# A change to a kernel

A Trainium2 kernel in Tile. Each change is traced through the code before it is run; then its result is given, and at the end why.

## The inputs

From the reference program:

~~~python
D_MODEL = 1024
BATCH = 1
SEQ = 256
DEPTH = 2
CONV_WIDTH = D_MODEL
CONV_TAPS = 3
RWKV_HEAD_DIM = 64
RWKV_WIDTH = D_MODEL
RWKV_HEADS = RWKV_WIDTH // RWKV_HEAD_DIM
RWKV_DECAY_LORA = max(32, int(round(1.8 * D_MODEL ** 0.5 / 32)) * 32)
RWKV_AAA_LORA = max(32, int(round(1.8 * D_MODEL ** 0.5 / 32)) * 32)
RWKV_MV_LORA = max(32, int(round(1.3 * D_MODEL ** 0.5 / 32)) * 32)
RWKV_GATE_LORA = max(32, int(round(0.6 * D_MODEL ** 0.8 / 32)) * 32)
RWKV_GN_EPS = 1e-5 * RWKV_HEAD_DIM
RWKV_COLS = 3 * RWKV_WIDTH + RWKV_DECAY_LORA + RWKV_AAA_LORA + RWKV_GATE_LORA
DILATED_GROUPS = ((128, 1), (512, 4), (2048, 16))
N_DIL_GROUPS = len(DILATED_GROUPS)
ATTN_HEADS_PER_GROUP = 8
ATTN_HEAD_DIM = 64
ATTN_WIDTH = N_DIL_GROUPS * ATTN_HEADS_PER_GROUP * ATTN_HEAD_DIM
ATTN_OUT_WIDTH = ATTN_HEADS_PER_GROUP * ATTN_HEAD_DIM
ATTN_BLOCK = 128
ROT_DIM = ATTN_HEAD_DIM // 4
ROPE_THETA = 500000.0
N_EXPERTS = 16
N_EXPERT_GROUPS = 4
TOP_K = 2
LN_EPS = 1e-5
~~~

The reference program's inputs, by name, type and shape:

~~~text
x: float32 [1, 256, 1024]
positions: int32 [1, 256]
ln_in_g: float32 [1024]
ln_in_b: float32 [1024]
w_in: float32 [2, 1024, 14112]
conv_w: float32 [2, 3, 1024]
rwkv_mu: float32 [2, 3360]
rwkv_w0: float32 [2, 1024]
rwkv_w2: float32 [2, 64, 1024]
rwkv_a0: float32 [2, 1024]
rwkv_a2: float32 [2, 64, 1024]
rwkv_g2: float32 [2, 160, 1024]
rwkv_v0: float32 [1, 1024]
rwkv_v1: float32 [1, 1024, 32]
rwkv_v2: float32 [1, 32, 1024]
rwkv_k_k: float32 [2, 1024]
rwkv_k_a: float32 [2, 1024]
rwkv_r_k: float32 [2, 16, 64]
rwkv_lnx_g: float32 [2, 1024]
rwkv_lnx_b: float32 [2, 1024]
p_a: float32 [2, 1024, 1024]
p_b: float32 [2, 1024, 1024]
p_c: float32 [2, 512, 1024]
w_o: float32 [2, 1024, 1024]
ln1_g: float32 [2, 1024]
ln1_b: float32 [2, 1024]
w_router: float32 [1024, 16]
router_bias: float32 [16]
w_gate: float32 [2, 16, 1024, 512]
w_up: float32 [2, 16, 1024, 512]
w_down: float32 [2, 16, 512, 1024]
ln2_g: float32 [2, 1024]
ln2_b: float32 [2, 1024]
~~~

## The kernel

This version passes the check below. Parts that the changes do not touch are left out, as marked.

~~~python
import math
import numpy as np
import concourse.bass as bass
import concourse.tile as tile
from concourse import mybir
F32 = mybir.dt.float32
F32R = mybir.dt.float32r
I32 = mybir.dt.int32
AF = mybir.ActivationFunctionType
ALU = mybir.AluOpType
AX = mybir.AxisListType
PSUM = bass.MemoryType.PSUM
D = 1024
S = 256
DEPTH = 2
KC = D // 128
NE = 16
CAP = 64
ALPHA = (2 * DEPTH) ** 0.25
LN_EPS = 1e-5
GN_EPS = 1e-5 * 64
C_DECAY = math.exp(-0.5)
GROUPS = ((128, 1), (512, 4), (2048, 16))
NEG = -1e30
FAR = 10000.0
O_GATE, O_CONV, O_RWKV, O_ATTN = 0, 3072, 6144, 9504
def _cm(v):
    return np.ascontiguousarray(v.reshape(-1, 128).T)
def _constants():
    p = np.arange(128)
    t = np.arange(64)
    out = {}
    out["ident"] = np.eye(128)
    scanm = np.ones((128, 512))
    scanm[:, ::64] = 0.0
# ... lines 36 to 43 left out
    out["eye32"] = (s == t).astype(np.float64)
    t = np.arange(64)
    out["blk"] = (p[:, None] // 64 == p[None] // 64).astype(np.float64)
    out["tri"] = (p[:, None] < p[None]).astype(np.float64)
    out["ones"] = np.ones((128, 128))
    am = []
    for window, d in GROUPS:
        i = (128 + p)[:, None]
        j = np.arange(256)[None]
        ok = (j <= i) & ((i - j) % d == 0) & (i - j <= window)
        am.append(np.where(ok, 0.0, NEG))
    out["amask"] = np.concatenate(am, axis=1)
    out["place"] = np.broadcast_to(t[None] - FAR, (128, 64))
    inv = np.float32(500000.0) ** (-np.arange(0, 16, 2, dtype=np.float32) / np.float32(16))
    rot = np.zeros((4, 32))
    rot[0::2, :8] = -inv
# ... lines 60 to 64 left out
    for k, v in out.items():
        i = int(k in mixer)
        off[k] = (i, sum(c.shape[1] for c in cols[i]), v.shape[1])
        cols[i].append(v.astype(np.float32))
    return off, [np.ascontiguousarray(np.concatenate(c, axis=1)) for c in cols]
_PCOLS = [("mu_r", 8), ("mu_k", 8), ("mu_v", 8), ("mu_l", 3), ("k_a", 8), ("w0", 8), ("a0", 8), ("v0", 8), ("k_k", 8),
          ("r_k", 8), ("lnx_g", 8), ("lnx_b", 8), ("conv", 24), ("lx_g", 8), ("lx_b", 8), ("l1_g", 8), ("l1_b", 8)]
_POFF = {}
# ... lines 73 to 76 left out
NPC = _n
NDV = _POFF["k_k"]
NPAR = 2 * NPC + KC * NE + NE
STAGES = [[(name, j) for stages in o for name, js in [stages.split()] for j in map(int, js)] for o in (
    ("wave 0", "conv 0123", "wave 1", "attn 0", "wave 2", "attn 1", "wave 3", "p_a 012", "p_c 0", "p_a 3", "p_c 123"),
    ("wave 0", "conv 012", "wave 1", "attn 0", "conv 3", "wave 2", "attn 1", "wave 3", "p_a 0123", "p_c 0123"))]
def _order(l):
    q = [0, 256, 512, 768]
    def wave(j):
        return [("w_in", O_RWKV + i * 1024 + 256 * j, 0) for i in range(3)]
    def attn(hh):
        return [("w_in", O_ATTN + i * 1536 + g * 512 + hh * 256, int(i == 2)) for g in range(3) for i in range(3)]
    def under(name, j):
        i = 0 if name == "p_a" else 2
        return [("w_in", O_GATE + i * 1024 + 256 * j, 0), (name, 256 * j, 1 if name == "p_c" else 0)]
# ... lines 92 to 129 left out
    def tiles(w, c, rows):
        k = w.shape[0] // 128
        t = w[:, c:c + 256].reshape(k, 128, 256).transpose(1, 0, 2)
        if rows:
            return [t[:, o:o + 4].reshape(128, 1024) for o in range(0, k, 4)]
        return [t[:, :, o:o + 128].reshape(128, 1024) for o in (0, 128)]
# ... lines 136 to 141 left out
        src = {n: f[n][l] for n in ("p_a", "p_b", "p_c", "w_o")}
        src["w_in"] = w
        wm.append(np.stack([t for n, c, rows in _order(l) for t in tiles(src[n], c, rows)]))
# ... lines 145 to 149 left out
    lo = np.zeros((DEPTH, 4, 128, 4, 256), np.float32)
# ... lines 151 to 176 left out
N4, N2, NG, NP, NZ, NSM, NSS, AHEAD, AHEAD_M, AHEAD_E, SPLIT, NM, NT = 31, 19, 6, 2, 1, 12, 2, 5, 22, 41, 2, 15, 16
AH = 4
LAG = ((0, 3, 1, 0, 1, 5, 0, 0, 0, 0, 1, 0), (1, 3, 0, 0, 0, 5, 1, 0, 2, 3, 1, 2))
class Net:
    def __init__(self, tc, ap, out, dbg=None):
        self.tc, self.nc, self.ap, self.out, self.dbg = tc, tc.nc, ap, out, dbg
        self.n = 0
    def _t(self, tag, bufs, shape, dt, name, pool=None):
        self.n += 1
        return (pool or self.sb).tile(list(shape), dt, tag=tag, bufs=bufs, name=f"{name}_{self.n}")
    def pair(self, shape, name, dt=F32):
        return [self.t4(shape, name, dt) for _ in range(2)]
    def t4(self, shape, name, dt=F32):
        return self._t("t4", N4, shape, dt, name)
    def t2(self, shape, name, dt=F32):
        return self._t("t2", N2, shape, dt, name, self.wk)
    def tg(self, shape, name, dt=F32):
        return self._t("tg", NG, shape, dt, name)
    def tp(self, shape, name):
        return self._t("tp", NP, shape, F32, name, self.wk)
    def tz(self, shape, name):
        return self._t("tz", NZ, shape, F32, name, self.wk)
    def sm(self, shape, name, dt=F32):
        return self._t("sm", NSM, shape, dt, name)
    def bank(self, name):
        self.n += 1
        return self.ps.tile([128, 512], F32, tag="b", bufs=8, name=f"{name}_{self.n}")
    def show(self, name, ap):
        if self.dbg is not None and name in self.dbg:
            for i in range(2):
                self.nc.sync.dma_start(self.dbg[name][:, i, :], ap[i])
    def c(self, name):
        i, o, w = self.coff[name]
        if i:
            return self.cstm[:, o:o + w]
        return self.cst[:, o - 128:o - 128 + w] if o else self.ident
    def pcol(self, t, l, name, j=0, w=1):
        o = l * (NDV if t is self.dv else NPC) + _POFF[name] + j
        return t[:, o:o + w]
# ... lines 216 to 229 left out
    def norm_params(self, i):
        g = self.t4([128, D], "ng")
        b = self.t4([128, D], "nb")
        n = self.ap["norms"]
        self.nc.sync.dma_start(g, n[2 * i:2 * i + 1, :].to_broadcast([128, D]))
        self.nc.sync.dma_start(b, n[2 * i + 1:2 * i + 2, :].to_broadcast([128, D]))
        return g, b
    def norm_scale(self, st, early=None):
        nc = self.nc
        mv = self.sm([128, 2, 2], "mv")
        for i in range(2):
            nc.vector.bn_aggr(mv[:, i, :], st[:, i, :, :])
        v = self.sm([128, 2], "v")
        nc.vector.tensor_scalar(v, mv[:, :, 1], LN_EPS, None, op0=ALU.add)
        if early is not None:
            early(mv)
        r = self.rsqrt(v, "ln", "nr")
        nm = self._t("nr", 4, [128, 2], F32, "nm")
        nc.vector.scalar_tensor_tensor(nm, mv[:, :, 0], -1.0, r, op0=ALU.mult, op1=ALU.mult)
        return r, nm, mv
    def to_cm(self, src):
        for pr in range(KC // 2):
            ps = self.bank("tr")
            for cc in range(2):
                for i in range(2):
                    self.nc.tensor.transpose(ps[:, cc * 256 + i * 128:cc * 256 + i * 128 + 128],
                                             src[i][:, (2 * pr + cc) * 128:(2 * pr + cc) * 128 + 128], self.c("ident"))
            yield pr, ps.rearrange("p (c t) -> p c t", c=2)
    def hilo(self, hi, lo, src, eng=None):
        r = self.nc.scalar.copy(hi, src)
        (eng or self.nc.vector).tensor_tensor(lo, src, hi.bitcast(F32), op=ALU.subtract)
        return r
    def warm(self, t, n=1):
        w = min(t.shape[1], 256)
        for _ in range(n):
            self.tc.keep_in_program_order(self.nc.tensor.matmul(self.wb[:, 0:256].rearrange("p (a b) -> p a b", b=w), self.c("ident"),
                                                                t[:, 0:w].unsqueeze(1).to_broadcast([128, 256 // w, w]), start=True, stop=True))
    def load(self, i):
        s, _, parts = self.plan[i]
        if self.mo is not None and not parts and len(self.inmo) < NM and (self.ahead == AHEAD or len(self.inmo) * NT <= self.int4 * NM):
            t = self._t("mo", NM, [128, s.shape[1]], F32, "mo", self.mo)
            self.inmo.add(i)
        else:
            t = self.t4([128, s.shape[1]], "raw")
            self.int4 += 1
        self.nc.sync.dma_start(t, s)
        self.loaded[i] = t
    def load_ahead(self, i, n):
        for j in range(i, min(n + self.ahead, len(self.plan))):
            if j not in self.loaded and (j < n + AHEAD or not self.plan[j][2]):
                self.load(j)
    def raw(self, i):
        self.load_ahead(i, i + 1)
        if self.mo is not None and self.ahead == AHEAD:
            j = next(j for j in range(i, len(self.plan)) if not self.plan[j][2])
            while j in self.loaded:
                j += 1
            if len(self.inmo) < NM:
                self.load(j)
        t = self.loaded[i].rearrange("p (k n) -> p k n", k=self.plan[i][1])
        self.loaded[i] = None
        if i in self.inmo:
            self.inmo.remove(i)
        else:
            self.int4 -= 1
        return t
    def next_raw(self):
        self.asked += 1
        return self.raw(self.asked - 1)
    def open_pool(self, name):
        p = self.tc.tile_pool(name=name, bufs=1)
        return p, p.__enter__()
    def split_ahead(self, eng=None, n=SPLIT + 1):
        r = []
        i = self.asked
        while i < len(self.plan) and not self.plan[i][2]:
            i += 1
        while len(self.pre) < n and i + len(self.pre) < len(self.plan) and self.plan[i + len(self.pre)][2]:
            w = self.raw(i + len(self.pre))
            hi = self.t4(w.shape, "wh", F32R)
            lo = self.t4(w.shape, "wl", F32R)
            r.append(self.hilo(hi, lo, w, eng))
            self.pre.append((hi, lo))
        return r
    def next_parts(self):
        self.split_ahead()
        self.asked += 1
        return self.pre.pop(0)
    def mm3(self, out, lh, ll, rh, rl, first, last):
        nc = self.nc
        nc.tensor.matmul(out, lh, rh, start=first, stop=False)
        nc.tensor.matmul(out, lh, rl, start=False, stop=False)
        nc.tensor.matmul(out, ll, rh, start=False, stop=last)
    def dense_w(self, x, tiles=((0, 128), (0, 128))):
        xh, xl = x
        ps = self.bank("dw")
        for c in range(2):
            if len(tiles[c]) == 0:
                continue
            o, m = tiles[c]
            if o == 0:
                wh, wl = self.next_parts()
            k = wh.shape[1]
            for kk in range(k):
                self.mm3(ps[:m, c * 256:c * 256 + 256], wh[:, kk, o:o + m], wl[:, kk, o:o + m],
                         xh[kk // 4][:, kk % 4, :], xl[kk // 4][:, kk % 4, :], kk == 0, kk == k - 1)
                if kk % 4 == 3:
                    self.pump()
        return ps
    def dense_t(self, x):
        xh, xl = x
        ps = [self.bank("dt") for _ in range(2)]
        for hf in range(2):
            wh, wl = self.next_parts()
            for i in range(2):
                t = slice(128 * i, 128 * i + 128)
                for kk in range(4):
                    self.mm3(ps[i][:, 0:256], xh[hf][:, kk, t], xl[hf][:, kk, t], wh[:, kk, :], wl[:, kk, :],
                             hf + kk == 0, hf + kk == 4)
                self.pump()
        return ps
    def pump(self):
        for g in list(self.chains):
            try:
                next(g)
            except StopIteration:
                self.chains.remove(g)
    def drain_attention(self):
        while any(g.__name__ == "attention" for g in self.chains):
            self.pump()
    def drain(self):
        while self.chains:
            self.pump()
    def shift(self, ps, l, mu, j, dst, m=128, nch=2):
        nc = self.nc
        for c in range(nch):
            z = ps[:m, c * 256:c * 256 + 256]
            d = dst[:m, c, :]
            nc.scalar.activation(d, z, AF.Identity, scale=self.pcol(self.dv, l, mu, j + c)[:m])
            nc.vector.scalar_tensor_tensor(d[:, 1:], z[:, 0:255], self.pcol(self.par, l, mu, j + c)[:m], d[:, 1:],
                                           op0=ALU.mult, op1=ALU.add)
    def sig(self, t):
        self.nc.vector.tensor_scalar(t, t, 0.5, 0.5, op0=ALU.mult, op1=ALU.add)
    def wave(self, l, w, r, k, v, lo, low, vf, yb):
# ... lines 374 to 376 left out
        lo, v2 = lo
# ... lines 378 to 390 left out
        for _ in range(LAG[l][0]):
            yield
        ps = self.bank("pw")
# ... lines 394 to 414 left out
        P = self.tp([128, 8, 65], "P")
# ... lines 416 to 462 left out
        def ch(t):
            return t.rearrange("p j (c2 par t) -> p (j c2) par t", par=2, t=64)
# ... lines 465 to 475 left out
        PC = self.sm([128, 2, 4, 2], "PC")
# ... lines 477 to 491 left out
                nc.tensor.transpose(tv[:, (c2 * 2 + j) * 128:(c2 * 2 + j) * 128 + 128], v[:, j, c2 * 128:c2 * 128 + 128], self.c("ident"))
# ... lines 493 to 495 left out
        UV = [self.t2([128, 2, 2, 2, 64], f"UV{p}") for p in range(2)]
# ... lines 497 to 502 left out
        for _ in range(LAG[l][1]):
            yield
        Z = self.tz([128, 2, 2, 4, 128], "Z")
# ... lines 506 to 522 left out
        XE = self.t2([128, 2, 8, 32], "XE")
        X, E = XE[:, 0], XE[:, 1]
        Zx = Z.rearrange("p q j (c2 par) t -> p (q j c2) (par t)", par=2)
        def strict(u, a, b):
            o = (1 - u) * 128 + u * 64
            return Zx[64 * u + a:64 * u + a + 32, :, o + b:o + b + 32]
        TF = self.t2([128, 8, 64], "TF")
        nv = n2.rearrange("p q j c -> p (q j c)")
        def scaled(d, u, a, b):
            h = slice(64 * u + a, 64 * u + a + 32)
            nc.vector.tensor_tensor(d[h], strict(u, a, b), nv[h].unsqueeze(2).to_broadcast([32, 8, 32]), op=ALU.mult)
# ... lines 534 to 541 left out
                nc.tensor.transpose(tb[:, c * 128:c * 128 + 128], bk[:, j, c, :], self.c("ident"))
            nc.scalar.copy(bkT[:, j, :, :].rearrange("p c t -> p (c t)"), tb)
        yield
        for _ in range(LAG[l][2]):
            yield
        TT = self.t2([128, 2, 8, 32], "TT")
        T, Tt = TT[:, 0], TT[:, 1]
        WW = self.t2([128, 2, 8, 32], "W")
        lev = self.c("lev")
        def bc(a):
            return a.unsqueeze(1).to_broadcast([128, 8, 32])
        def flat(a):
            return a.rearrange("p i t -> p (i t)")
        def below(lv):
            nc.vector.tensor_tensor(E, X, bc(lev[:, 32 * lv:32 * lv + 32]), op=ALU.mult)
        def prod(lhs, rhs, name):
            b = self.bank(name)
            for i in range(8):
                for h in range(4):
                    hs = slice(32 * h, 32 * h + 32)
                    nc.tensor.matmul(b[hs, i * 32:i * 32 + 32], lhs[hs, i, :], rhs[hs, i, :], start=True, stop=True, tile_position=(32 * h, 32 * h))
            return b[:, 0:256].rearrange("p (i t) -> p i t", t=32)
# ... lines 564 to 571 left out
        for lv in range(1, 5):
            W = WW[:, lv % 2]
# ... lines 574 to 587 left out
        bv = b[:, 0:256].rearrange("p (i t) -> p i t", t=32)
# ... lines 589 to 593 left out
        W = WW[:, 1]
# ... lines 595 to 601 left out
        bv = b[:, 0:256].rearrange("p (i t) -> p i t", t=32)
# ... lines 603 to 611 left out
        for _ in range(LAG[l][3]):
# ... lines 613 to 616 left out
        for c in range(4):
# ... lines 618 to 628 left out
            G = self.t2([128, 2, 64], "G")
# ... lines 630 to 665 left out
        for _ in range(LAG[l][4]):
            yield
        y8 = y.rearrange("p a b c t -> p (a b c) t")
        sm = self.sm([128, 8], "gs")
        nc.vector.tensor_reduce(sm, y8, axis=AX.X, op=ALU.add)
        nc.vector.tensor_scalar(sm, sm, -1.0 / 64, None, op0=ALU.mult)
        nc.vector.tensor_tensor(y8, y8, sm.unsqueeze(2).to_broadcast([128, 8, 64]), op=ALU.add)
# ... lines 673 to 679 left out
        nc.vector.tensor_tensor(y8, y8, rs.unsqueeze(2).to_broadcast([128, 8, 64]), op=ALU.mult)
        for _ in range(LAG[l][5]):
# ... lines 682 to 684 left out
            nc.tensor.transpose(yt[:, c * 128:c * 128 + 128], y[:, c // 2, c % 2].rearrange("p q t -> p (q t)"), self.c("ident"))
# ... lines 686 to 694 left out
    def router_tables(self):
        nc = self.nc
        self.gw, self.gsum = [], []
        for l in range(DEPTH):
            gw = self.const.tile([128, KC, NE], F32, name=f"gw{l}")
# ... lines 700 to 708 left out
            gsum = self.const.tile([128, 2, NE], F32, name=f"gsum{l}")
# ... lines 710 to 712 left out
    def rope_tables(self):
        nc = self.nc
        pos = self.t2([128, S], "pos", I32)
        nc.sync.dma_start(pos, self.ap["pos"].to_broadcast([128, S]))
        a = self.t2([128, S], "ang")
        nc.vector.tensor_copy(a, pos)
# ... lines 719 to 728 left out
        self.sin = self.const.tile([128, S], F32, name="sin")
        self.cos = self.const.tile([128, S], F32, name="cos")
        nc.scalar.activation(self.sin, a, AF.Sin)
        nc.scalar.activation(m, a, AF.Sin, scale=0.5)
        nc.vector.tensor_tensor(m, m, m, op=ALU.mult)
        nc.vector.tensor_scalar(self.cos, m, -2.0, 1.0, op0=ALU.mult, op1=ALU.add)
    def attention(self, l, hh, g, q, k, v, st, yc):
        nc = self.nc
        for _ in range(LAG[l][6]):
            yield
        T = []
        for t, name in ((q, "qT"), (k, "kT")):
            tmp = self.t2([128, 2, S], "rt")
            for o in range(4):
                d, e = slice(32 * o, 32 * o + 32), slice(32 * (o ^ 1), 32 * (o ^ 1) + 32)
                nc.scalar.copy(tmp[d], t[e])
                yield
            nc.vector.tensor_tensor(tmp, tmp, self.sin.unsqueeze(1).to_broadcast([128, 2, S]), op=ALU.mult)
            nc.vector.tensor_tensor(t, t, self.cos.unsqueeze(1).to_broadcast([128, 2, S]), op=ALU.mult)
            nc.vector.tensor_tensor(t, t, tmp, op=ALU.add)
            T.append(t)
            yield
        for _ in range(LAG[l][7]):
            yield
        qT, kT = T
        s0 = self.t2([128, 2, 2, 128], "s0")
        s1 = self.t4([128, 2, 2, 256], "s1")
        mx = self.sm([128, 2, 2, 2], "mx")
        am = self.c("amask")
        for qb in range(2):
            nk = 128 * (qb + 1)
            s = (s0, s1)[qb]
            b = [self.bank("sc") for _ in range(2)]
            for hp in range(2):
                for e in range(2):
                    he = slice(64 * e, 64 * e + 64)
                    nc.tensor.matmul(b[e][:, hp * nk:hp * nk + nk], qT[he, hp, qb * 128:qb * 128 + 128], kT[he, hp, 0:nk], start=True, stop=True)
            yield
            o = g * 256 + 128 - qb * 128
            for e in range(2):
                nc.vector.tensor_tensor(s[:, e, :, :], b[e][:, 0:2 * nk].rearrange("p (h t) -> p h t", h=2),
                                        am[:, o:o + nk].unsqueeze(1).to_broadcast([128, 2, nk]), op=ALU.add)
                if e == 0:
                    yield
            yield
            nc.vector.tensor_reduce(mx[:, qb].rearrange("p hp e -> p e hp"), s, axis=AX.X, op=ALU.max)
        for _ in range(LAG[l][8]):
            yield
        nm = self.sm([128, 8], "nmx")
        m8 = mx.rearrange("p a b c -> p (a b c)")
        nc.vector.tensor_scalar(nm, m8, -0.125, None, op0=ALU.mult)
        if g:
            acc, den0, nm0 = st[-1]
            nc.vector.tensor_tensor(nm, nm0, nm, op=ALU.min)
            al = self.sm([128, 8], "al")
            nc.vector.tensor_tensor(al, nm, nm0, op=ALU.subtract)
            nc.scalar.activation(al, al, AF.Exp)
        den = self.sm([128, 8], "den")
        for qb in range(2):
            s = (s0, s1)[qb]
            for hp in range(2):
                for e in range(2):
                    i = qb * 4 + hp * 2 + e
                    nc.scalar.activation(s[:, e, hp, :], s[:, e, hp, :], AF.Exp, bias=nm[:, i:i + 1], scale=0.125, accum_out=den[:, i:i + 1])
            yield
        for _ in range(LAG[l][9]):
            yield
        pts = []
        for qb in range(2):
            s = (s0, s1)[qb]
            for kb in range(qb + 1):
                b = self.bank("pt")
                for hp in range(2):
                    for e in range(2):
                        o = (hp * 2 + e) * 128
                        nc.tensor.transpose(b[:, o:o + 128], s[:, e, hp, kb * 128:kb * 128 + 128], self.c("ident"))
                t = self.t2([128, 4, 128], "PT")
                nc.scalar.copy(t.rearrange("p a b -> p (a b)"), b)
                pts.append(t)
                yield
        for _ in range(LAG[l][10]):
            yield
        o = self.bank("o")
        for qb in range(2):
            for hp in range(2):
                for kb in range(qb + 1):
                    for e in range(2):
                        h = 2 * hp + e
                        nc.tensor.matmul(o[64 * e:64 * e + 64, hp * 256 + qb * 128:hp * 256 + qb * 128 + 128], v[:, kb, h * 64:h * 64 + 64],
                                         pts[qb + kb][:, h, :], start=(kb == 0), stop=(kb == qb))
        yield
        t = self.t2([128, 2, 256], "oc")
        nc.scalar.copy(t.rearrange("p a b -> p (a b)"), o)
        yield
        o = self.bank("o")
        for qb in range(2):
            for hp in range(2):
                nc.tensor.transpose(o[:, qb * 256 + hp * 128:qb * 256 + hp * 128 + 128], t[:, hp, qb * 128:qb * 128 + 128], self.c("ident"))
        yield
        ov = o.rearrange("p (a t) -> p a t", t=64)
        def bc(a):
            return a.unsqueeze(2).to_broadcast([128, 8, 64])
        if g == 0:
            acc = self.t2([128, 8, 64], "acc")
            nc.vector.tensor_copy(acc, ov)
            st.append((acc, den, nm))
        else:
            dn = self.sm([128, 8], "dn")
            nc.vector.tensor_tensor(dn, den0, al, op=ALU.mult)
            nc.vector.tensor_tensor(den, dn, den, op=ALU.add)
            nc.vector.tensor_tensor(acc, acc, bc(al), op=ALU.mult)
            nc.vector.tensor_tensor(acc, acc, ov, op=ALU.add)
            st.append((acc, den, nm))
        yield
        if g == 2:
            acc, dn, _ = st[-1]
            rd = self.sm([128, 8], "rd")
            nc.vector.reciprocal(rd, dn)
            nc.vector.tensor_tensor(acc, acc, bc(rd), op=ALU.mult)
            yield
            for _ in range(LAG[l][11]):
                yield
            b = self.bank("ya")
            for cc in range(2):
                for i in range(2):
                    nc.tensor.transpose(b[:, cc * 256 + i * 128:cc * 256 + i * 128 + 128],
                                        acc[:, i * 4 + cc * 2:i * 4 + cc * 2 + 2, :].rearrange("p h t -> p (h t)"), self.c("ident"))
            yield
            hi, lo = yc
            bv = b.rearrange("p (c t) -> p c t", c=2)
            self.hilo(hi[0][:, 2 * hh:2 * hh + 2, :], lo[0][:, 2 * hh:2 * hh + 2, :], bv)
            yield
    def mixer(self, l, h, vf):
        nc = self.nc
        self.ahead = AHEAD
        wk, self.wk = self.open_pool(f"wk{l}")
        self.cstm = self._t("tm", 1, self.ap["cstm"].shape, F32, "cstm", self.wk)
        src, (r, nm, mv) = h
        self.wb = self.bank("warm")
        self.warm(self.ident, 0)
        self.warm(mv.rearrange("p i n -> p (i n)"), 0 if l else 4)
        h = self.pair([128, D], "h")
        for hf in range(2):
            o = slice(512 * hf, 512 * hf + 512)
            nc.scalar.activation(h[0][:, o], src[0][hf], AF.Identity, bias=nm[:, 0:1], scale=r[:, 0:1])
            nc.vector.tensor_scalar(h[1][:, o], src[1][hf], r[:, 1:2], nm[:, 1:2], op0=ALU.mult, op1=ALU.add)
        if l == 0:
            first = self.split_ahead(nc.gpsimd, 1)
        x = (self.pair([128, 4, S], "xh", F32R), self.pair([128, 4, S], "xl", F32R))
        import contextlib
        with self.tc.issue_after(first[0].ins) if l == 0 else contextlib.nullcontext():
            for pr, ps in self.to_cm(h):
                o = slice(2 * pr % 4, 2 * pr % 4 + 2)
                t = self.t2([128, 2, 256], "xc")
                for c in range(2):
                    g, b = self.pcol(self.par, l, "lx_g", 2 * pr + c), self.pcol(self.par, l, "lx_b", 2 * pr + c)
                    if c:
                        nc.vector.tensor_scalar(t[:, c, :], ps[:, c, :], g, b, op0=ALU.mult, op1=ALU.add)
                    else:
                        nc.scalar.activation(t[:, c, :], ps[:, c, :], AF.Identity, bias=b, scale=g)
                self.hilo(x[0][pr // 2][:, o, :], x[1][pr // 2][:, o, :], t)
        self.warm(nm, 1 if l else 4)
        lA = self.t2([128, 2, 256], "lA")
        ps = self.dense_w(x, ((0, 128), (0, 128)))
# ... lines 893 to 898 left out
        def lows():
# ... lines 900 to 927 left out
            for i, t in enumerate((xs, xv)[:l + 1]):
                nc.scalar.copy(t, xt[:, i, :])
            yield
            for i, t in enumerate((xs, xv)[:l + 1]):
                nc.vector.tensor_tensor(t[64:96], xt[64:96, i, :], t[64:96].bitcast(F32), op=ALU.subtract)
        self.chains.append(lows())
        low = xh, xl, xg, xs, xv
        self.tc.keep_in_program_order(nc.sync.dma_start(self.cstm, self.ap["cstm"]))
        yb = self.pair([128, 4, S], "yb")
        def wave(w):
            lo = self.t4([128, 4, 256], "lo")
            nc.sync.dma_start(lo.rearrange("p a b -> p (a b)"), self.ap["lo"][l, w])
            if l:
                v2 = self.t2([128, 256], "v2")
                nc.sync.dma_start(v2, self.ap["lov"][w])
            rkv = []
            for i, mu in enumerate(("mu_r", "mu_k", "mu_v")):
                ps = self.dense_w(x)
                d = self.t2([128, 2, 256], "rkv"[i])
                self.shift(ps, l, mu, 2 * w, d)
                if i == 2 and l == 0:
                    nc.sync.dma_start(vf[:, 2 * w:2 * w + 2, :], d)
                rkv.append(d)
            if self.serial:
                self.drain()
            self.chains.append(self.wave(l, w, *rkv, (lo, v2 if l else None), low, vf, yb))
        def attn(hh, yc):
            st = []
            for g in range(3):
                qkv = []
                for i in range(3):
                    t = self.t2([128, 2, 256], "qkv"[i])
                    if i < 2:
                        nc.scalar.copy(t, two(self.dense_w(x)))
                    else:
                        ps = self.dense_t(x)
                        for ii in range(2):
                            nc.scalar.copy(t[:, ii, :], ps[ii][:, 0:256])
                    qkv.append(t)
                if self.serial:
                    self.drain()
                self.chains.append(self.attention(l, hh, g, *qkv, st, yc))
        def two(ps):
            return ps.rearrange("p (c t) -> p c t", c=2)
        def gate():
            ps = self.dense_w(x)
            t = self.tg([128, 2, 256], "gate")
            nc.scalar.activation(t, two(ps), AF.Tanh, scale=0.5)
            return t
        def under(t, ps, m):
            nc.vector.scalar_tensor_tensor(t, t, 1.0, two(ps), op0=ALU.add, op1=ALU.mult)
            if m is not None:
                nc.vector.tensor_tensor(t, m, t, op=ALU.add)
            return t
# ... lines 982 to 984 left out
        def conv(j):
            ps = self.dense_w(x)
            tc_ = self.t2([128, 2, 256], "tc")
            nc.scalar.copy(tc_, two(ps))
            ps = self.dense_w(x)
            t = self.tp([128, 2, 258], "tcv")
            nc.gpsimd.memset(t[:, :, 0:2], 0.0)
            nc.vector.tensor_tensor(t[:, :, 2:258], two(ps), tc_, op=ALU.mult)
            a = self.t2([128, 2, 256], "cv")
# ... lines 994 to 1047 left out
        st = self.sm([128, 2, 4, 6], "st")
# ... lines 1049 to 1074 left out
        def centred(mv):
            for i in range(2):
                nc.vector.scalar_tensor_tensor(lg[:, i, :], gsum[:, 0, :], mv[:, i, 0:1], lb[i][:, 0:NE], op0=ALU.mult, op1=ALU.subtract)
        r, nm, _ = self.norm_scale(st, centred)
# ... lines 1079 to 1081 left out
    def moe(self, l, u, r, nm, lg):
# ... lines 1083 to 1087 left out
        def s16(n):
            return self.sm([128, 2, NE], n)
        def s2(n):
            return self.sm([128, 2], n)
        def b16(a):
            return a.unsqueeze(2).to_broadcast([128, 2, NE])
        V = nc.vector
# ... lines 1095 to 1097 left out
        sm = s2("sm")
# ... lines 1099 to 1104 left out
        def before(a, n, name):
            d = self._t("sq", 2, [128, n, 4, 4], F32, name)
            V.tensor_tensor(d, a.unsqueeze(2).to_broadcast([128, n, 4, 4]), a.unsqueeze(3).to_broadcast([128, n, 4, 4]), op=ALU.subtract)
            d16 = d.rearrange("p n a b -> p n (a b)")
            V.tensor_tensor(d16, d16, self.c("before").unsqueeze(1).to_broadcast([128, n, 16]), op=ALU.is_gt)
            c = self.sm([128, n, 4], name)
            V.tensor_reduce(c, d, axis=AX.X, op=ALU.add)
            return c
# ... lines 1113 to 1134 left out
        def places(g):
            o = self.tg([128, 2, 4, 64], "O", F32R)
            e = slice(4 * g, 4 * g + 4)
            for i in range(2):
                last_o[0] = V.tensor_tensor(o[:, i], io, rr[:, i, e].unsqueeze(2).to_broadcast([128, 4, 64]), op=ALU.is_equal)
            return o
# ... lines 1141 to 1149 left out
        V.tensor_reduce(sm, comb, axis=AX.X, op=ALU.add)
        V.reciprocal(sm, sm)
        V.tensor_scalar(sm, sm, 0.5, None, op0=ALU.mult)
        V.tensor_tensor(comb, comb, b16(sm), op=ALU.mult)
# ... lines 1154 to 1168 left out
        acc = [[self.bank("acc") for _ in range(2)] for _ in range(2)]
        def gather(O, b, k, kks=range(2), parts=range(2)):
            for kk in kks:
                for part in parts:
                    for i in range(2):
                        nc.tensor.matmul(b[:, kk * 256:kk * 256 + 256], us[part][i][:, (k + kk) * 128:(k + kk) * 128 + 128],
                                         O[:, i].rearrange("p e t -> p (e t)"), start=(kk + part + i == 0), stop=(part + i == 2), skip_group_check=True)
        ends = [None, None]
        def gathered(xg, b, k):
            for kk in range(2):
                d = xg[k // 4][:, (k + kk) % 4, :, :].rearrange("p a t -> p (a t)")
                sc, bi = self.pcol(self.par, l, "l1_g", k + kk), self.pcol(self.par, l, "l1_b", k + kk)
                if kk:
                    ends[1] = V.tensor_scalar(d, b[:, 256:512], sc, bi, op0=ALU.mult, op1=ALU.add)
                else:
                    ends[0] = nc.scalar.activation(d, b[:, 0:256], AF.Identity, bias=bi, scale=sc)
        def rows(O, p, pp, ot, cs):
            n = 2 * NE
            b = self.bank("ot")
            for i in range(2):
                o = O[:, i, 2 * pp:2 * pp + 2, :].rearrange("p e t -> p (e t)")
                nc.tensor.matmul(b[:, 128 * i:128 * i + 128 + n], o, pick[:, n * (1 - i):n * (1 - i) + 128 + n], start=(i == 0), stop=(i == 1), skip_group_check=True)
            V.tensor_copy(ot[:, pp, :].rearrange("p (a t) -> p a t", a=2), b[:, 0:256 + 2 * n].rearrange("p (a t) -> p a t", a=2)[:, :, 0:128])
            for e in range(2):
                h = slice(64 * e, 64 * e + 64)
                w = b[h, 128:128 + n].rearrange("p (a e) -> p e a", a=2)[:, 2 * p + 2 * pp + e, :]
                V.tensor_reduce(cs[h, pp:pp + 1], w, axis=AX.X, op=ALU.add)
        def back(p, hf, ot, yy, pin=False):
            for i in range(2):
                for y in yy:
                    m = nc.tensor.matmul(acc[i][hf], ot[:, p % 2, i * 128:i * 128 + 128], y, start=(p == 0 and y is yy[0]),
                                         stop=(p == NE // 2 - 1 and y is yy[1]))
                    if pin:
                        self.tc.keep_in_program_order(m)
        st = self.sm([128, 2, 2, 6], "st")
        def stats(hf):
            for i in range(2):
                V.bn_stats(st[:, i, hf, :], acc[i][hf])
# ... lines 1207 to 1214 left out
        def alpha(hf):
            for part in us:
                for i in range(2):
                    self.tc.keep_in_program_order(nc.tensor.matmul(acc[i][hf], pick[:, 2 * NE:2 * NE + 128],
                                                                   part[i][:, hf * 512:hf * 512 + 512], start=False, stop=False))
        for p in range(NE // 2):
# ... lines 1221 to 1260 left out
            if more:
# ... lines 1262 to 1265 left out
                gather(nxt, bg[1], kg + 2, (0,))
            else:
                alpha(p % 2)
            b = self.bank("ht")
            for k in range(4):
                nc.tensor.transpose(b[:, k * 128:k * 128 + 128], t[:, k * 128:k * 128 + 128], self.c("ident"))
            ht = self.tg([128, 4, 128], "hT")
            nc.scalar.copy(ht.rearrange("p a b -> p (a b)"), b)
            if more:
                gather(nxt, bg[1], kg + 2, (1,))
                gathered(xn, bg[1], kg + 2)
            else:
                back(*late, True)
            if p == NE // 2 - 5:
                gb = self.norm_params(1 + 2 * l)
            yy = []
            for hf in range(2):
                b = self.bank("db")
                for k in range(4):
                    if k % 2 == 0:
                        raw = [self.next_raw() for _ in range(2)]
                    if p == NE // 2 - 1 and hf and k == 2:
                        back(p, 0, ot, yy[0])
                        stats(0)
                        self.mo = None
                        self.split_ahead(nc.gpsimd, 1)
                    for e in range(2):
                        nc.tensor.matmul(b[64 * e:64 * e + 64, :], ht[:, k, 64 * e:64 * e + 64], raw[e][:, k % 2, :],
                                         start=(k == 0), stop=(k == 3))
                yh, yl = self.tg([128, 512], "yh", F32R), self.tg([128, 512], "yl", F32R)
                w = cs[:, p % 2:p % 2 + 1]
                last = nc.scalar.activation(yh, b, AF.Copy, scale=w)
                V.scalar_tensor_tensor(yl, b, w, yh.bitcast(F32), op0=ALU.mult, op1=ALU.subtract)
                yy.append((yh, yl))
            if p < NE // 2 - 1:
                back(p, 0, ot, yy[0])
# ... lines 1302 to 1306 left out
        with self.tc.If(most > CAP):
            self.rest(l, acc, over, u, [t.rearrange("p k a t -> p k (a t)") for t in xg], [w.rearrange("p k n -> p (k n)") for w in raw],
                      (t, ht))
            stats(0)
            stats(1)
        self.mo_pool.__exit__(None, None, None)
        return acc, self.norm_scale(st)
    def rest(self, l, acc, over, u, uc, bufs, half):
        nc = self.nc
        for k in range(KC):
            b = self.bank("ru")
            for i in range(2):
                nc.tensor.transpose(b[:, 128 * i:128 * i + 128], u[i][:, 128 * k:128 * k + 128], self.c("ident"))
            nc.scalar.copy(uc[k // 4][:, k % 4, :], b[:, 0:S])
        nc.sync.dma_start(self.ovd.rearrange("e p i -> p i e"), over)
        with self.tc.For_i(0, NE, 1) as e:
            oe = self.sm([128, 2], "oe")
            nc.sync.dma_start(oe, self.ovd[bass.ds(e, 1)].rearrange("a p i -> p (a i)"))
            def part(w, k):
                t = bufs[self.turn]
                self.turn = 1 - self.turn
                nc.sync.dma_start(t, self.ap["we"][l, bass.ds(e, 1), w].rearrange("a p n -> p (a n)"))
                return t.rearrange("p (k n) -> p k n", k=k)
# ... lines 1330 to 1344 left out
                    nc.tensor.transpose(b[:, k * 128:k * 128 + 128], t[:, k * 128:k * 128 + 128], self.c("ident"))
# ... lines 1346 to 1354 left out
    def build(self, serial=False, layers=DEPTH):
# ... lines 1356 to 1358 left out
        with tc.tile_pool(name="const", bufs=1) as self.const, tc.tile_pool(name="sb", bufs=1) as self.sb, \
                tc.tile_pool(name="ps", bufs=1, space=PSUM) as self.ps:
# ... lines 1361 to 1364 left out
            self.ident = self.const.tile([128, 128], F32, name="ident")
            nc.sync.dma_start(self.ident, ap["cst"][:, 0:128])
            self.par = self.const.tile([128, NPAR], F32, name="par")
            nc.sync.dma_start(self.par, ap["par"])
            self.cst = self.const.tile([128, cst[0].shape[1] - 128], F32, name="cst")
# ... lines 1370 to 1386 left out
            self.pick = self.const.tile([128, 128 + 4 * NE], F32R, name="pick")
            nc.scalar.copy(self.pick[:, 2 * NE:2 * NE + 128], self.ident)
            self.dv = self.const.tile([128, DEPTH * NDV], F32, name="dv")
# ... lines 1390 to 1402 left out
            self.hsave = nc.dram_tensor("hsave", (DEPTH, 2, 128, D), F32).ap()
            self.ovd = nc.dram_tensor("ovd", (NE, 128, 2), F32).ap()
            vf = nc.dram_tensor("vfirst", (128, KC, S), F32).ap()
# ... lines 1406 to 1418 left out
_IN = ["x", "pos", "cst", "cstm", "par", "wm", "wl", "lo", "lov", "we", "norms"]
def kernel(**inputs):
    import concourse.bacc as bacc
    from concourse.bass_utils import run_bass_kernel_spmd
    arr = _layout(inputs)
    nc = bacc.Bacc("TRN2", target_bir_lowering=False, num_devices=1)
    aps = {n: nc.dram_tensor(f"in_{n}", arr[n].shape, mybir.dt.from_np(arr[n].dtype), kind="ExternalInput").ap() for n in _IN}
    out = nc.dram_tensor("out_h", (S, D), F32, kind="ExternalOutput").ap()
    with tile.TileContext(nc) as tc:
        Net(tc, aps, out).build()
    r = run_bass_kernel_spmd(nc, [{f"in_{n}": arr[n] for n in _IN}], core_ids=[0])
    return r.results[0]["out_h"].reshape(1, S, D)
~~~

## The check

Each version is built for the chip and then run in the instruction-level simulator with its race detector on. The run must end, and the outputs must be finite and agree with the reference within bounds. A version can fail by a data race, a semaphore race, a deadlock, NaN or inf, wrong values, a read of memory that it has not written, or a refusal by the build. The simulator fills memory that was never written with NaN and refuses most reads of bytes that still belong to an earlier tile. Tile gives a tile its slot at its first write; tiles of one tag take their slots in the order in which the code first writes them, while other ready work may be reordered; a deadlock over slots is found when the kernel is built.

## Change 1, to the kernel above

~~~diff
--- before.py
+++ after.py
@@ -48,9 +48,10 @@
     out["ones"] = np.ones((128, 128))
     am = []
     for window, d in GROUPS:
-        i = (128 + p)[:, None]
-        j = np.arange(256)[None]
-        ok = (j <= i) & ((i - j) % d == 0) & (i - j <= window)
+        n = 1 + (d % 2 == 0)
+        i = (256 // n - 128 + p)[:, None]
+        j = np.arange(256 // n)[None]
+        ok = (j <= i) & (n * (i - j) % d == 0) & (n * (i - j) <= window)
         am.append(np.where(ok, 0.0, NEG))
     out["amask"] = np.concatenate(am, axis=1)
     out["place"] = np.broadcast_to(t[None] - FAR, (128, 64))
@@ -255,8 +256,8 @@
                     self.nc.tensor.transpose(ps[:, cc * 256 + i * 128:cc * 256 + i * 128 + 128],
                                              src[i][:, (2 * pr + cc) * 128:(2 * pr + cc) * 128 + 128], self.c("ident"))
             yield pr, ps.rearrange("p (c t) -> p c t", c=2)
-    def hilo(self, hi, lo, src, eng=None):
-        r = self.nc.scalar.copy(hi, src)
+    def hilo(self, hi, lo, src, eng=None, copy=None):
+        r = (copy or self.nc.scalar.copy)(hi, src)
         (eng or self.nc.vector).tensor_tensor(lo, src, hi.bitcast(F32), op=ALU.subtract)
         return r
     def warm(self, t, n=1):
@@ -299,7 +300,7 @@
     def open_pool(self, name):
         p = self.tc.tile_pool(name=name, bufs=1)
         return p, p.__enter__()
-    def split_ahead(self, eng=None, n=SPLIT + 1):
+    def split_ahead(self, eng=None, n=SPLIT + 1, copy=None):
         r = []
         i = self.asked
         while i < len(self.plan) and not self.plan[i][2]:
@@ -308,7 +309,7 @@
             w = self.raw(i + len(self.pre))
             hi = self.t4(w.shape, "wh", F32R)
             lo = self.t4(w.shape, "wl", F32R)
-            r.append(self.hilo(hi, lo, w, eng))
+            r.append(self.hilo(hi, lo, w, eng, copy))
             self.pre.append((hi, lo))
         return r
     def next_parts(self):
@@ -336,13 +337,13 @@
                 if kk % 4 == 3:
                     self.pump()
         return ps
-    def dense_t(self, x):
+    def dense_t(self, x, step=1):
         xh, xl = x
         ps = [self.bank("dt") for _ in range(2)]
         for hf in range(2):
             wh, wl = self.next_parts()
             for i in range(2):
-                t = slice(128 * i, 128 * i + 128)
+                t = slice(128 * i, 128 * i + 128) if step == 1 else slice(i, S, 2)
                 for kk in range(4):
                     self.mm3(ps[i][:, 0:256], xh[hf][:, kk, t], xl[hf][:, kk, t], wh[:, kk, :], wl[:, kk, :],
                              hf + kk == 0, hf + kk == 4)
@@ -743,8 +744,13 @@
                 d, e = slice(32 * o, 32 * o + 32), slice(32 * (o ^ 1), 32 * (o ^ 1) + 32)
                 nc.scalar.copy(tmp[d], t[e])
                 yield
-            nc.vector.tensor_tensor(tmp, tmp, self.sin.unsqueeze(1).to_broadcast([128, 2, S]), op=ALU.mult)
-            nc.vector.tensor_tensor(t, t, self.cos.unsqueeze(1).to_broadcast([128, 2, S]), op=ALU.mult)
+            for a, b in ((tmp, self.sin), (t, self.cos)):
+                if g:
+                    a = a.rearrange("p c (q t) -> p c q t", q=2)
+                    b = b.rearrange("p (t q) -> p q t", q=2).unsqueeze(1).to_broadcast([128, 2, 2, 128])
+                else:
+                    b = b.unsqueeze(1).to_broadcast([128, 2, S])
+                nc.vector.tensor_tensor(a, a, b, op=ALU.mult)
             nc.vector.tensor_tensor(t, t, tmp, op=ALU.add)
             T.append(t)
             yield
@@ -752,19 +758,19 @@
             yield
         qT, kT = T
         s0 = self.t2([128, 2, 2, 128], "s0")
-        s1 = self.t4([128, 2, 2, 256], "s1")
+        s1 = self.t4([128, 2, 2, 128] if g else [128, 2, 2, 256], "s1")
         mx = self.sm([128, 2, 2, 2], "mx")
         am = self.c("amask")
         for qb in range(2):
-            nk = 128 * (qb + 1)
+            k0, nk = (128 * qb, 128) if g else (0, 128 * (qb + 1))
             s = (s0, s1)[qb]
             b = [self.bank("sc") for _ in range(2)]
             for hp in range(2):
                 for e in range(2):
                     he = slice(64 * e, 64 * e + 64)
-                    nc.tensor.matmul(b[e][:, hp * nk:hp * nk + nk], qT[he, hp, qb * 128:qb * 128 + 128], kT[he, hp, 0:nk], start=True, stop=True)
-            yield
-            o = g * 256 + 128 - qb * 128
+                    nc.tensor.matmul(b[e][:, hp * nk:hp * nk + nk], qT[he, hp, qb * 128:qb * 128 + 128], kT[he, hp, k0:k0 + nk], start=True, stop=True)
+            yield
+            o = 128 + g * 128 if g else 128 - qb * 128
             for e in range(2):
                 nc.vector.tensor_tensor(s[:, e, :, :], b[e][:, 0:2 * nk].rearrange("p (h t) -> p h t", h=2),
                                         am[:, o:o + nk].unsqueeze(1).to_broadcast([128, 2, nk]), op=ALU.add)
@@ -774,16 +780,19 @@
             nc.vector.tensor_reduce(mx[:, qb].rearrange("p hp e -> p e hp"), s, axis=AX.X, op=ALU.max)
         for _ in range(LAG[l][8]):
             yield
-        nm = self.sm([128, 8], "nmx")
+        if g:
+            nm, den = self.sm([128, 8], "nmx"), self.sm([128, 8], "den")
+        else:
+            pk = self.sm([128, 2, 8], "pk")
+            den, nm = pk[:, 0, :], pk[:, 1, :]
         m8 = mx.rearrange("p a b c -> p (a b c)")
         nc.vector.tensor_scalar(nm, m8, -0.125, None, op0=ALU.mult)
         if g:
-            acc, den0, nm0 = st[-1]
+            acc, den0, nm0 = st[g - 1]
             nc.vector.tensor_tensor(nm, nm0, nm, op=ALU.min)
             al = self.sm([128, 8], "al")
             nc.vector.tensor_tensor(al, nm, nm0, op=ALU.subtract)
             nc.scalar.activation(al, al, AF.Exp)
-        den = self.sm([128, 8], "den")
         for qb in range(2):
             s = (s0, s1)[qb]
             for hp in range(2):
@@ -796,7 +805,7 @@
         pts = []
         for qb in range(2):
             s = (s0, s1)[qb]
-            for kb in range(qb + 1):
+            for kb in range(1 if g else qb + 1):
                 b = self.bank("pt")
                 for hp in range(2):
                     for e in range(2):
@@ -811,14 +820,26 @@
         o = self.bank("o")
         for qb in range(2):
             for hp in range(2):
-                for kb in range(qb + 1):
+                for kb in range(qb if g else 0, qb + 1):
                     for e in range(2):
                         h = 2 * hp + e
                         nc.tensor.matmul(o[64 * e:64 * e + 64, hp * 256 + qb * 128:hp * 256 + qb * 128 + 128], v[:, kb, h * 64:h * 64 + 64],
-                                         pts[qb + kb][:, h, :], start=(kb == 0), stop=(kb == qb))
+                                         pts[qb if g else qb + kb][:, h, :], start=(g > 0 or kb == 0), stop=(kb == qb))
+        if not g:
+            b = self.bank("pk")
+            for qb in range(2):
+                for i in range(2):
+                    nc.tensor.matmul(b[64 * qb:64 * qb + 64, i * 8:i * 8 + 8], self.c("ident").rearrange("p (t q) -> p q t", q=2)[:, i, :],
+                                     pk[:, :, qb * 4:qb * 4 + 4], start=True, stop=True)
+            pk = self.sm([128, 2, 2, 4], "pk")
+            nc.vector.tensor_copy(pk, b[:, 0:16].rearrange("p (i n h) -> p n i h", i=2, n=2))
+            den, nm = (pk[:, i].rearrange("p a b -> p (a b)") for i in range(2))
         yield
         t = self.t2([128, 2, 256], "oc")
-        nc.scalar.copy(t.rearrange("p a b -> p (a b)"), o)
+        if g:
+            nc.scalar.copy(t.rearrange("p a b -> p (a b)"), o)
+        else:
+            nc.scalar.copy(t.rearrange("p a (q t) -> p a q t", q=2), o.rearrange("p (a t q) -> p a q t", a=2, q=2))
         yield
         o = self.bank("o")
         for qb in range(2):
@@ -841,7 +862,7 @@
             st.append((acc, den, nm))
         yield
         if g == 2:
-            acc, dn, _ = st[-1]
+            acc, dn, _ = st[g]
             rd = self.sm([128, 8], "rd")
             nc.vector.reciprocal(rd, dn)
             nc.vector.tensor_tensor(acc, acc, bc(rd), op=ALU.mult)
@@ -855,8 +876,8 @@
                                         acc[:, i * 4 + cc * 2:i * 4 + cc * 2 + 2, :].rearrange("p h t -> p (h t)"), self.c("ident"))
             yield
             hi, lo = yc
-            bv = b.rearrange("p (c t) -> p c t", c=2)
-            self.hilo(hi[0][:, 2 * hh:2 * hh + 2, :], lo[0][:, 2 * hh:2 * hh + 2, :], bv)
+            bv = b.rearrange("p (c q t) -> p c q t", c=2, q=2)
+            self.hilo(*(a[0][:, 2 * hh:2 * hh + 2, :].rearrange("p c (t q) -> p c q t", q=2) for a in (hi, lo)), bv)
             yield
     def mixer(self, l, h, vf):
         nc = self.nc
@@ -957,10 +978,12 @@
                 qkv = []
                 for i in range(3):
                     t = self.t2([128, 2, 256], "qkv"[i])
-                    if i < 2:
+                    if i < 2 and g:
+                        nc.scalar.copy(t.rearrange("p c (q t) -> p c q t", q=2), self.dense_w(x).rearrange("p (c t q) -> p c q t", c=2, q=2))
+                    elif i < 2:
                         nc.scalar.copy(t, two(self.dense_w(x)))
                     else:
-                        ps = self.dense_t(x)
+                        ps = self.dense_t(x, 1 + (g > 0))
                         for ii in range(2):
                             nc.scalar.copy(t[:, ii, :], ps[ii][:, 0:256])
                     qkv.append(t)
@@ -1288,7 +1311,7 @@
                         back(p, 0, ot, yy[0])
                         stats(0)
                         self.mo = None
-                        self.split_ahead(nc.gpsimd, 1)
+                        self.split_ahead(nc.gpsimd, 1, nc.gpsimd.tensor_copy)
                     for e in range(2):
                         nc.tensor.matmul(b[64 * e:64 * e + 64, :], ht[:, k, 64 * e:64 * e + 64], raw[e][:, k % 2, :],
                                          start=(k == 0), stop=(k == 3))
~~~

### Trace

1. The diff, hunk by hunk.
 - `_constants`: `amask` becomes 256 + 128 + 128 columns.
 - `hilo` and `split_ahead` gain `copy`.
 - `dense_t` gains `step`, which strides the stationary slice.
 - Rope: permuted sin/cos when `g` is nonzero.
 - Scores: one 128-wide key block per `qb`, a smaller `s1` (tag `t4`), a new mask offset.
 - `nm`/`den` (tag `sm`): packed into `pk` when `g` is 0.
 - `st[-1]` becomes `st[g - 1]` and `st[g]`.
 - `pts`: two entries instead of three when `g` is nonzero.
 - `o` matmuls: diagonal blocks only. A new bank `pk` and a second `sm` tile hold permuted `den`/`nm`.
 - `oc`: permuted copy for `g == 0`.
 - `ya`: un-permuted on writing `yc`.
 - `attn`: q/k copied by parity, v by `dense_t(x, 2)`.
 - MoE: the split copy moves to GpSimd.

2. Masks. For d=4 and 16, n=2, so `i` is p (256//2 - 128 = 0) and `j` is 0..127. The test `n * (i - j) % d` is the old test on tokens 2i+q and 2j+q. Odd differences were masked before, since d is even, so cross-parity blocks may be dropped. The windows 512 and 2048 exceed 255. Offsets: g=0 reads 128..256 for qb=0 and 0..256 for qb=1; g=1 reads 256..384; g=2 reads 384..512. These match the concatenation, and the printed packing code takes widths from `v.shape[1]`. The rest of `_constants` is left out.

3. Is q/k order the same as v order? q/k: `t[:, c, q*128+t]` receives column c*256+2t+q. v: `slice(i, S, 2)` gives 128 tokens for i=0 (0..254) and for i=1 (1..255), so `v[:, i]` row t is token 2t+i. The orders agree. Rope reads sin at 2t+q through `"p (t q) -> p q t"`, broadcast to [128,2,2,128], which is three free dims, as `before` already uses in its [128,n,4,4] operands. `tmp` is copied from the already permuted `t`, so its positions match too.

4. Stationary operand with step 2. Each partition is read at an element step of 8 bytes, aligned to 4. The Trainium skill's SBUF page takes partitions from dim 0 and makes later dims element steps, so the pattern is expressible, and addresses are element-aligned.

5. Scores for g=1, qb=1: k0=128, nk=128; bank columns hp*128..+128, so 256 used; `s1` is [128,2,2,128] and `s[:, e]` matches [128,2,128]. For g=0, qb=1: k0=0, nk=256, 512 columns, as before. The tag `t4` keeps its slot size because [128,1024] tiles share it.

6. `pts` and `o`. For g>0, `range(1)` appends entry 0 for qb=0 and entry 1 for qb=1. The matmul uses `v[:, qb]` with `pts[qb]`, start true and stop true. For g=0, `pts[qb + kb]` gives 0, 1, 2 with start at kb=0. Each output column is therefore started and closed.

7. The packing matmuls at g=0. `ident` viewed "p q t" at `i` is columns 2t+i, [128,64]. Output partition 64*qb+t, column i*8+n*4+h, holds `pk[2t+i, n, qb*4+h]`, token 128qb+2t+i, which is index 64qb+t of parity i. The copy gives `pk2[:, n, i, h]`; flattening gives i*4+h, with n=0 for `den` and n=1 for `nm`. This agrees with the order `qb*4 + hp*2 + e` later groups use. Every one of the 16 input columns is written first: `nm` by the `tensor_scalar`, `den` by the eight `accum_out`s. Thus no NaN enters the product with the identity's zeros.

8. Do the two `start=True` matmuls in one bank spoil each other? By the PSUM page of the Trainium skill, a start clears bits, not data. i=0 is finished when i=1 clears the bits, and nothing accumulates afterwards. The qb halves are different quadrants. All 128 partitions of columns 0..15 are written before `tensor_copy` reads them.

9. Is the shape pair legal? Output is a [64,8] slice, moving operand [128,2,4]: 8 elements each. Other calls give matching ranks, as `warm` does by rearranging its output. The Trainium skill does not say whether a builder compares ranks; element counts agree, leaving this as a residual risk.

10. Bank supply. `pk` is written and read in one step, beside `o`. For l=0, `o` comes at g0's 23rd next; pump 23 lies in g2's `dense_t` (pumps 21 to 24). Held there: two `dt`, `o`, `pk`, making four of eight. What a wave holds across yields is partly left out. `pk` releases without waiting for a later step.

11. Is `st[g - 1]` filled in time? Each dense call pumps 4 times, so 12 pumps separate groups. Layer 1: g0 appends after 1+10+6+2+2+3+3+1+3 = 31 yields, in its 32nd next. g1 reads after 1+10+6+2 = 19, in its 20th next, pump 32. That is the same pump, but `list(self.chains)` advances g0 first. g1 now has one yield fewer, so it appends in its 31st next, ahead of g2's read at 32. Layer 0: append at 26, read at 29. `st[g]` at g=2 follows its own third append, so it exists.

12. `sm` slots. g=0 formerly took `mx`, `nmx`, `den`; now `mx`, `pk`, `pk2`. What stays live for g1 falls from two tiles to one. `pk` frees after the packing. For g>0, `den` is allocated earlier but first written at the same place, so its slot order does not move.

13. `oc` and `ya`. g=0: `t[:, hp, q*128+t]` takes `o` column hp*256+2t+q, so the transposes yield rows by parity, matching step 7. g>0 is already in that order, hence `acc` adds like to like. At the end bank columns c*256+q*128+t go to `yc` position 2t+q, for hi, lo and `bv` alike, all [128,2,2,128]. `hilo` receives hi, lo, src in that order, and every token position is written.

14. GpSimd copy. Source and destination are `t4` SBUF tiles, so no PSUM is touched. GpSimd already wrote the F32R `lo` in this call. The subtract reads `hi` on the same partitions, hence the same core, and Tile records the dependence. `lo = src - hi` follows whatever rounding `hi` got. The `first[0].ins` call in the mixer keeps its ScalarE copy.

15. Weighing. No definite fault was found. The riskiest new access is the read of `den0`/`nm0` across permutations, closed by `pk[:, i].rearrange` after the `p n i h` copy. Residual doubts are the rank difference in step 9 and unseen bank holders in step 10. The forecast is that the version passes.

Verdict before the run: it passes the check (chance of passing: 82 in 100).

### Result

The version passed the check. It also gave the right result on a Trainium2 chip.

## Why change 1 passed

A near version deadlocked:

~~~text
DeadlockException: Deadlock detected!
Tile G_2145_14692 (needed by I-14693, InstTensorCopy from kernel.py::631) is waiting for a slot of tag 't2' of pool 'wk1' (bufs=19); all of that tag's slots are held by TF_2021_13647, UV0_1995_13482, UV1_1996_13483, acc_2132_14610, gt_1969_13336, k_2061_14054, k_2136_14624, q_2048_13907, r_2111_14471, s0_2084_14327, s1_2085_14328, v2_2090_14340, v_1940_13181, v_2032_13758, v_2073_14202, xg_1473_9648, xrh_1472_9647, xs_1474_9649, y_2108_14461.
[cut]
~~~

From that version to this one:

~~~diff
--- before.py
+++ after.py
@@ -759,5 +759,5 @@
         qT, kT = T
         s0 = self.t2([128, 2, 2, 128], "s0")
-        s1 = self.t2([128, 2, 2, 128], "s1") if g else self.t4([128, 2, 2, 256], "s1")
+        s1 = self.t4([128, 2, 2, 128] if g else [128, 2, 2, 256], "s1")
         mx = self.sm([128, 2, 2, 2], "mx")
         am = self.c("amask")
~~~

The passing version holds because data order and supply both survive the parity split. q, k and v use one order (`"p (c t q) -> p c q t"` and `slice(i, S, 2)`), the dropped blocks had odd differences that the old mask already forbade, and `ya` writes tokens back through `"p c (t q) -> p c q t"`.

A place where a near version broke was slot supply. For `g` above 0, `s1` shrinks to 512 floats, 2 KiB per partition, which makes tag `t2` tempting. The version keeps `self.t4(...)`, the tag of the old kernel's `s1`.

The near version used `self.t2` there. Its build stopped with `G_2145_14692` waiting for `t2` of `wk1`; all 19 slots were held, `s1_2085_14328` and `s0_2084_14327` among them. The rule, from the message and the stated Tile behaviour: a tile waits for a slot of its tag, and one tag's tiles are first written in code order. Likely cycle: `s0` and `s1` are released only after the transposes into the `pt` banks, and these banks stand in tag `b` behind the wave's `ub`, whose matmul reads `G`. The message does not name that pair. With `s1` in `t4`, that holder leaves `t2`. It is the only difference: in both versions each later group writes two `PT` tiles instead of the old kernel's three.

The trace in hindsight. The forecast was right, by the data-order argument of steps 2 to 7 and 13, with bank and timing counts in 10 and 11. Recounted: 12 pumps between groups; layer 1 appends in g0's 32nd next and g1 reads in its 20th, the same pump with g0 first; layer 0 gives 26 against 29.

The gap is `t2` supply: step 5 noted only that `s1` fits a `t4` slot, and no step asked what holding it in `t2` would cost. Steps 2 and 10 rest partly on left-out lines, as they say. The pass settles step 9's rank doubt and step 10's bank doubt for this build; the chip run, which was also right, settles the values there.

To carry over. When a change shrinks a tile so that it would fit a smaller tag, check which tag it is taken from and count that tag's long-lived holders: here a score tile kept until later tiles of the same tag are written could close a slot cycle.
